# A change to a kernel

A Trainium2 kernel in Tile. Each change is traced through the code before it is run; then its result is given, and at the end why.

## The inputs

From the reference program:

~~~python
D_MODEL = 1024
BATCH = 1
SEQ = 256
DEPTH = 2
CHUNK = 64
Q_BLOCK = 128
HEAD_DIM = 64
N_HEADS_FOX = 6
N_HEADS_SB = 5
N_HEADS_DSA = 5
W_FOX = N_HEADS_FOX * HEAD_DIM
W_SB = N_HEADS_SB * HEAD_DIM
W_DSA = N_HEADS_DSA * HEAD_DIM
KV_LATENT = 128
N_IDX_HEADS = 4
IDX_DIM = 64
TOPK_MAX = 256
ROPE_THETA = 500000.0
ROPE_DIM = HEAD_DIM // 4
D_FF = 2816
N_BRANCH = 3
EPS = 1e-6
D_IN = 3 * W_FOX + N_HEADS_FOX + 3 * W_SB + W_DSA + KV_LATENT + N_IDX_HEADS * IDX_DIM + IDX_DIM + N_IDX_HEADS + N_BRANCH * D_MODEL
SWA_Q_HEADS = 8
SWA_KV_HEADS = 2
SWA_WINDOW = 128
MOBA_HEADS = 8
MOBA_BLOCK = 256
MOBA_TOPK = 3
MOBA_Q_CHUNK = 32
D_FF_2 = 4 * D_MODEL
ROPE_THETA_2 = 10000.0
NORM_EPS = 1e-6
NEG_INF = -1e30
SWA_Q_W = SWA_Q_HEADS * HEAD_DIM
SWA_KV_W = SWA_KV_HEADS * HEAD_DIM
MOBA_W = MOBA_HEADS * HEAD_DIM
IN_SPLITS = [SWA_Q_W, SWA_KV_W, SWA_KV_W, MOBA_W, MOBA_W, MOBA_W, D_MODEL, D_MODEL]
IN_W = int(sum(IN_SPLITS))
_drawn_inputs = setup_inputs
def setup_inputs(seed=0):
    out = dict(first_inputs(seed))
    for name, value in second_inputs(seed + 1).items():
        if name != "x":
            out[name + "_2"] = value
    return out
def setup_inputs(seed=0):
    import zlib
    import numpy as np
    out = dict(_drawn_inputs(seed))
    spreads = {}
    factors = {'g_kv_latent': 7.096,
     'g_idx_k': 3.031,
     'g_ffn2': 4.048,
     'g_final': 2.805,
     'rms_mix_2': 8.0,
     'q_norm_swa_2': 8.0,
     'k_norm_swa_2': 8.0,
     'q_norm_moba_2': 8.0,
     'k_norm_moba_2': 8.0,
     'swa_sinks_2': 8.0}
    for name, (base, spread) in spreads.items():
        noise = np.random.default_rng([zlib.crc32(name.encode()), seed]).standard_normal(out[name].shape)
        drawn = base * np.exp(spread * noise) if base else spread * noise
        out[name] = __import__('jax').numpy.asarray(drawn.astype(out[name].dtype))
    for name, factor in factors.items():
        out[name] = (out[name] * factor).astype(out[name].dtype)
    return out
~~~

## The kernel

This version passes the check below. Parts that the changes do not touch are left out, as marked.

~~~python
from contextlib import ExitStack
import concourse.bass as bass
import concourse.tile as tile
from concourse import mybir
from concourse._compat import with_exitstack
F32 = mybir.dt.float32
F32R = mybir.dt.float32r
BF16 = mybir.dt.bfloat16
I32 = mybir.dt.int32
AF = mybir.ActivationFunctionType
ALU = mybir.AluOpType
AX = mybir.AxisListType
PSUM = bass.MemoryType.PSUM
D = 1024
DFF = 2816
EPS = 1e-6
NEG = -1e30
BLOCKED = -3.0e38
TAKEN = -3.4e38
MAGIC = 12582912.0
NBUF = 8
NRAW = 4
NS8 = 7
NS2 = 18
LEAD = 6
SKEW_2 = 7
SKEW_1 = 6
JOB_GAP = 2
PREP_WAIT = 5
SEL_WAIT = 2
FIRST_GATES = 3
# ... lines 32 to 56 left out
def tile_kernel(ctx: ExitStack, tc: tile.TileContext, a, out, stages=99):
    nc = tc.nc
    V, S, T, G = nc.vector, nc.scalar, nc.tensor, nc.gpsimd
    def pool(name, bufs, **kw):
        return ctx.enter_context(tc.tile_pool(name=name, bufs=bufs, **kw))
    const = pool("const", 1)
    rawp = pool("rawp", NRAW)
    hip = pool("hip", NBUF)
    lop = pool("lop", NBUF)
    s8p = pool("s8p", NS8)
# ... lines 67 to 69 left out
    trp = pool("trp", 5, space=PSUM)
    dram = pool("dram", 1, space=bass.MemoryType.DRAM)
    ctx.enter_context(tc.manual_schedule())
    def slab8(shape, dt=F32):
        return s8p.tile(shape, dt, name="s8", tag="s8")
    spare = []
    def slab4():
        if not spare:
            both = slab8([128, 2, 4, 256])
            spare.append(both[:, 1])
            return both[:, 0]
        return spare.pop()
    def slab2(shape, dt=F32):
        return s2p.tile(shape, dt, name="s2", tag="s2")
    def bank():
        return trp.tile([128, 512], F32, name="tr")
# ... lines 86 to 88 left out
    def bc(ap, shape):
        return ap.to_broadcast(shape)
    def tk(t):
        return slice(t * 128, (t + 1) * 128)
    x = [const.tile([128, D], F32, name=f"x{t}") for t in range(2)]
    ident = const.tile([128, 128], F32, name="ident")
    cols = const.tile([128, NCOLS], F32, name="cols")
# ... lines 96 to 102 stand in the diff
    modd = [dram.tile([12, 512], F32, name=f"modd{l}") for l in range(2)]
# ... lines 104 to 110 stand in the diff
    def setup_late():
        yield 10
        S.activation(csil, cols[:, COLS["c_2"]:COLS["c_2"] + 8], AF.Silu)
        spawn(chores())
        mk = slab2([128, 3, 128])
# ... lines 116 to 118 left out
        for dst, src in ((tri, a["tri"]), (mk, a["masks"]), (rope1, a["rope1"]), (pi, a["pos"]), (inv, bc(a["inv"][None, :], [128, 32]))):
            nc.sync.dma_start(out=dst, in_=src)
            yield 2
        for l in range(2):
            for c, n, nm in ((0, 6, "b_forget"), (8, 8, "swa_sinks_2"), (32, 64, "g_idx_k")):
# ... lines 124 to 130 stand in the diff
        V.tensor_copy(pf, pi)
        w = slab2([128, 3, 2, 32])
        ang, n, nh = w[:, 0], w[:, 1], w[:, 2]
        for t in range(2):
            V.tensor_scalar(ang[:, t], inv, pf[:, t:t + 1], None, op0=ALU.mult)
        for first in (True, False):
            V.tensor_scalar(n, ang, 0.15915494309189535, MAGIC, op0=ALU.mult, op1=ALU.add)
            V.tensor_scalar(n, n, -MAGIC, None, op0=ALU.add)
            if first:
                V.tensor_scalar(nh, n, 1.0 / 4096, MAGIC, op0=ALU.mult, op1=ALU.add)
                V.tensor_scalar(nh, nh, -MAGIC, 4096.0, op0=ALU.add, op1=ALU.mult)
                V.tensor_sub(n, n, nh)
            for c in TWO_PI:
                if first:
                    V.scalar_tensor_tensor(ang, nh, -c, ang, op0=ALU.mult, op1=ALU.add)
                V.scalar_tensor_tensor(ang, n, -c, ang, op0=ALU.mult, op1=ALU.add)
            yield 2
        V.tensor_scalar(nh, ang, 1.5707963267948966, None, op0=ALU.add)
        V.tensor_scalar(n, nh, PI, -6.283185307179586, op0=ALU.is_gt, op1=ALU.mult)
# ... lines 150 to 154 left out
        spawn(launcher())
    chains = []
    jobs = []
    def spawn(gen):
        chains.append([0, gen])
# ... lines 160 to 168 left out
    def launcher():
        while True:
            kind = next((k for k in jobs if k[0]()), None)
            while kind is not None and kind[2]:
                spawn(kind[2].pop(0)())
                yield kind[1]
            if kind is not None:
                jobs.remove(kind)
            yield 1
    def transposes(src, n=128):
        pt = trp.tile([128, 4, 128], F32, name="tr")
        for i, s in enumerate(src):
            T.transpose(pt[:n, i, :], s, ident)
        return pt
    def chunks(src, k):
        return [src[:, i * 128:(i + 1) * 128] for i in range(k)]
    class HT:
        def __init__(self, sizes=None):
            self.q, self.done = {}, set()
            self.at = [(i, j) for i, n in enumerate(sizes or [4] * 8) for j in range(n)]
        def tile(self, i):
            if i not in self.q:
                self.q[i] = slab8([128, 4, 2, 256], F32R)
            return self.q[i][:, :, 0], self.q[i][:, :, 1]
        def put(self, i, t, src, n=4):
            h, l = self.tile(i)
            S.activation(h[:, :n, tk(t)], src, AF.Copy)
            yield 1
            V.tensor_sub(l[:, :n, tk(t)], src, h[:, :n, tk(t)].bitcast(F32))
            self.done |= {(i, j, t) for j in range(n)}
        def ready(self, kc, t):
            return (*self.at[kc], t) in self.done
        def get(self, kc, t, p):
# ... lines 202 to 210 stand in the diff
            self.ps = {}
            self.cols = [(n0, 0, n)] if second is None else [(n0, 0, n // 2), (second, n // 2, n // 2)]
            self.rows = [min(128, K - k) for k in range(0, K, 128)]
        def needs(self, t):
            return (t,)
        def multiply(self, t, ps, k, hi, lo):
            pr = self.rows[k]
            ps = ps[:, :self.n]
            xh, xl = self.h.get(k, t, pr)
# ... lines 220 to 237 stand in the diff
            self.kind, self.A, self.sh, self.gB = kind, A, sh, gB
            self.y = {}
            self.hT = HT()
            w = const.tile([128, 2, 8], F32, name=f"prep{len(preps)}")
# ... lines 242 to 244 left out
        def square(self, t, nh, o=0):
            S.activation(slab2([128, 512], BF16), x[t][:, nh * 512:(nh + 1) * 512], AF.Square, scale=1.0 / 32,
                         accum_out=self.ms[:, t, o + nh:o + nh + 1])
        def rsqrt(self, t):
            ms = self.ms[:, t]
            V.tensor_scalar(ms[:, 0:1], ms[:, 0:1], ms[:, 1:2], EPS, op0=ALU.add, op1=ALU.add)
            G.tensor_tensor(self.r[t], ms[:, 0:1], nhalf[:, 0:1], op=ALU.pow)
        def half(self, t, nh):
# ... lines 253 to 255 left out
            if self.kind == 1:
# ... lines 257 to 259 left out
                yield from self.put(t, nh, xs)
                return
            if self.kind == "final":
                V.tensor_tensor(xs, xs, self.gB[nh], op=ALU.mult)
                self.square(t, nh, 2)
            y = self.y[t, nh] = slab2([128, 512])
            V.tensor_tensor(y, xs, self.A[nh], op=ALU.mult)
# ... lines 267 to 291 left out
        def put(self, t, nh, src):
            pt = transposes(chunks(src, 4))
# ... lines 294 to 330 left out
        ps = bank()
# ... lines 332 to 352 left out
    held = []
# ... lines 354 to 361 left out
    def plan_ffn(l, prep, w_gu, w_down, nxt, before_down=None):
        sizes = [4, 4, 4, 4, 4, 2]
        aT = HT(sizes)
        for j in range(6):
            n, c0 = sizes[j] * 128, sum(sizes[:j]) * 128
            sg = {}
            def silu(t, ps, n=n, sg=sg):
                sg[t] = slab2([128, 512])
                S.activation(sg[t][:, :n], ps[:, :n], AF.Silu, scale=prep.r[t])
                yield
            def mul(t, ps, n=n, sg=sg, j=j):
                act = slab2([128, 512])
                V.scalar_tensor_tensor(act[:, :n], ps[:, :n], prep.r[t], sg.pop(t)[:, :n], op0=ALU.mult, op1=ALU.mult)
                yield ACT_WAIT
                pt = transposes(chunks(act, n // 128))
                yield 1
                yield from aT.put(j, t, pt[:, :n // 128], n // 128)
            def both(t, ps, silu=silu, mul=mul):
                yield from silu(t, ps[:, 0:256])
                yield from mul(t, ps[:, 256:512])
            if n == 256:
                plan.append(Block(w_gu[l], D, c0, 512, prep.hT, both, second=DFF + c0))
            else:
                plan.append(Block(w_gu[l], D, c0, n, prep.hT, silu, skew=SKEW_1 * (j == 0)))
                plan.append(Block(w_gu[l], D, DFF + c0, n, prep.hT, mul))
        if before_down:
            before_down()
        for nh in range(2):
            def add(t, ps, nh=nh):
                xs = x[t][:, nh * 512:(nh + 1) * 512]
                V.scalar_tensor_tensor(xs, ps, 0.5, xs, op0=ALU.mult, op1=ALU.add)
                yield from nxt.half(t, nh)
            if nh and nxt.kind == "final":
# ... lines 395 to 412 stand in the diff
            if sink is None:
                V.tensor_scalar(ngm[:, t:t + 1], mx[:, t:t + 1], sc, None, op0=ALU.mult)
# ... lines 415 to 423 stand in the diff
        yield 1
        if sink is not None:
            V.tensor_add(sm, sm, es)
        V.reciprocal(mx, sm)
        for t, (c0, w) in enumerate(TS):
            V.tensor_scalar(P[:, c0:c0 + w], P[:, c0:c0 + w], mx[:, t:t + 1], None, op0=ALU.mult)
        yield P_WAIT
        pt = transposes(chunks(P, 3))
        yield 1
# ... lines 433 to 456 stand in the diff
            S.activation(hi[:n, h // 2], ps[:n, 0:256], AF.Copy)
            yield 1
            V.tensor_sub(lo[:n, h // 2], ps[:n, 0:256], hi[:n, h // 2].bitcast(F32))
            self.got += len(held)
    def plan_mixer(l, prep, nxt):
        w = a["w_in"][l]
        hT, r = prep.hT, prep.r
        F = {}
        flags = set()
        def rope(v, t, heads):
            s = slab2([128, 2, 6, 16])
            z = v[:, :, 0:16]
            for cs in range(2):
                V.tensor_tensor(s[:, cs, :heads], z, bc(rope1[:, t, cs, None, :], [128, heads, 16]), op=ALU.mult)
            V.tensor_sub(v[:, :, 0:8], s[:, 0, :heads, 0:8], s[:, 1, :heads, 8:16])
            V.tensor_add(v[:, :, 8:16], s[:, 0, :heads, 8:16], s[:, 1, :heads, 0:8])
# ... lines 473 to 478 stand in the diff
            wi = F["wi"][:, t]
            iT = F["iT"]
            I = slab2([128, 512])
            S.activation(I[:, 0:448], ps[:, 0:448], AF.Copy, scale=r[t])
            S.activation(wi[:, 0:4], ps[:, 448:452], AF.Copy, scale=r[t])
            yield 1
            if t == 0:
                for u in range(2):
                    V.tensor_scalar(r8[u], r[u], 0.125, None, op0=ALU.mult)
            jk = slab2([128, 128])
            ms = wi[:, 4:6]
            V.scalar_tensor_tensor(jk, I[:, 0:128], 1.0 / 128, I[:, 0:128], op0=ALU.mult, op1=ALU.mult, accum_out=ms[:, 0:1])
            V.scalar_tensor_tensor(jk[:, :64], I[:, 384:448], 1.0 / 64, I[:, 384:448], op0=ALU.mult, op1=ALU.mult, accum_out=ms[:, 1:2])
            V.tensor_scalar(ms, ms, EPS, None, op0=ALU.add)
            G.tensor_tensor(wi[:, 6:8], ms, nhalf[:, 0:2], op=ALU.pow)
            yield 2
            V.scalar_tensor_tensor(I[:, 384:448], I[:, 384:448], wi[:, 7:8], rowb[:, l, 32:96], op0=ALU.mult, op1=ALU.mult)
            rope(I[:, 128:448].rearrange("p (h d) -> p h d", d=64), t, 5)
            V.tensor_copy(I[:, 448:512], I[:, 384:448])
            yield 2
            pt = transposes(chunks(I, 4))
# ... lines 500 to 506 stand in the diff
        def index_scores():
# ... lines 508 to 531 stand in the diff
            for _ in range(8):
                for t, (c0, wd) in enumerate(TS):
                    m8 = small.tile([128, 8], F32, name="m8")
                    V.max(out=m8, in_=acc[:, c0:c0 + wd])
                    V.match_replace(out=acc[:, c0:c0 + wd], in_to_replace=m8, in_values=acc[:, c0:c0 + wd], imm_value=TAKEN)
                    yield 1
            F["sel"] = slab2([128, 384], BF16)
            V.tensor_scalar(F["sel"], acc, -3.2e38, NEG, op0=ALU.is_gt, op1=ALU.mult)
            yield SEL_WAIT
            flags.add("sel")
        yc = Pairs(5)
        def qc(t, ps):
            Q = slab2([128, 512])
            S.activation(Q[:, 0:320], ps[:, 0:320], AF.Copy, scale=r[t])
            while ("idx", t) not in flags:
                yield 1
# ... lines 548 to 553 stand in the diff
            rk = F["wi"][:, t, 6:7]
            S.activation(Q[:, 320:384], kv[:, 0:64], AF.Copy, scale=rk)
            S.activation(F["vc"][:, t], kv[:, 64:128], AF.Copy, scale=rk)
            yield 1
            rope(Q[:, 0:384].rearrange("p (h d) -> p h d", d=64), t, 6)
            V.tensor_copy(Q[:, 384:448], Q[:, 320:384])
            V.tensor_copy(Q[:, 448:512], Q[:, 320:384])
# ... lines 561 to 588 stand in the diff
            def f(t, ps):
                F[name, t] = slab2([128, 512])
                S.activation(F[name, t][:, :n], ps[:, :n], AF.Copy, scale=r[t])
# ... lines 592 to 620 stand in the diff
            yield from vf(t, ps)
            if t == 0:
                return
            yield 1
            f = small.tile([128, 2, 6], F32, name="f")
            fa = small.tile([128, 2, 6], F32, name="fa")
            for u in range(2):
                V.tensor_add(f[:, u], F["va", u][:, 384:390], rowb[:, l, 0:6])
            yield 2
            S.activation(fa, f, AF.Abs)
            S.activation(fa, fa, AF.Exp, scale=-1.0)
            S.activation(fa, fa, AF.Ln, bias=1.0)
# ... lines 633 to 635 left out
            V.tensor_scalar(f, f, 8.0, None, op0=ALU.mult)
            yield 5
            ps = bank()
            T.matmul(ps[:, 0:6], tri[:, 0:128], f[:, 0], start=True, stop=True)
            T.matmul(ps[:, 8:14], tri[:, 128:256], f[:, 0], start=True, stop=False)
            T.matmul(ps[:, 8:14], tri[:, 0:128], f[:, 1], start=False, stop=True)
# ... lines 642 to 644 left out
            flags.add("c8")
        def qa(t, ps):
            if t == 0:
                F["qe"], F["qo"] = slab4(), slab4()
                G.memset(F["qe"][64:128, 0:3], 0.0)
                G.memset(F["qo"][0:64, 0:3], 0.0)
                G.memset(F["qe"][64:65, 0:3], 1.0)
                G.memset(F["qo"][0:1, 0:3], 1.0)
            z = slab2([128, 384])
            S.activation(z, ps[:, :384], AF.Copy, scale=r[t])
            yield 3
            pt = transposes(chunks(z, 3))
            yield 1
            S.activation(F["qe"][0:64, 0:3, tk(t)], pt[0:64, 0:3], AF.Copy)
            V.tensor_copy(F["qo"][64:128, 0:3, tk(t)], pt[64:128, 0:3])
            flags.add(("qa", t))
        def ka(t, ps):
            if t == 0:
                F["ke"], F["ko"] = slab4(), slab4()
            ze, zo = slab2([128, 3, 128]), slab2([128, 3, 128])
            G.memset(ze[:, :, 64:128], 0.0)
            G.memset(zo[:, :, 0:64], 0.0)
            kv = ps[:, :384].rearrange("p (h e d) -> p h e d", e=2, d=64)
            S.activation(ze[:, :, 0:64], kv[:, :, 0], AF.Copy, scale=r[t])
            S.activation(zo[:, :, 64:128], kv[:, :, 1], AF.Copy, scale=r[t])
            while "c8" not in flags:
# ... lines 671 to 675 left out
            for z, nm in ((ze, "ke"), (zo, "ko")):
                pt = transposes([z[:, i] for i in range(3)])
                yield 1
                S.activation(F[nm][:, 0:3, tk(t)], pt[:, 0:3], AF.Copy)
            flags.add(("ka", t))
# ... lines 681 to 688 stand in the diff
        plan.append(Block(w, D, 1798, 320, hT, value("vb", 320)))
        plan.append(Block(w, D, 2118, 320, hT, qc))
        plan.append(Block(w, D, 768, 390, hT, va))
        plan.append(Block(w, D, 1158, 320, hT, sb_side("qb", r8)))
        plan.append(Block(w, D, 1478, 320, hT, sb_side("kb", r)))
        plan.append(Block(w, D, 0, 384, hT, qa))
# ... lines 695 to 703 stand in the diff
        def gate(i, nh):
            def f(t, ps):
                gates[i, nh, t] = slab2([128, 512])
                S.activation(gates[i, nh, t], ps, AF.Copy, scale=r[t])
                yield
            plan.append(Block(w, D, 2890 + i * D + nh * 512, 512, hT, f))
        for nh in range(2):
# ... lines 711 to 713 left out
            plan_merge(nh, ((yc, a["w_up_dsa"][l], 320, 2), (yb, a["w_up_sb"][l], 320, 1), (ya, a["w_up_fox"][l], 384, 0)), gates, mT)
        for nh in range(2):
            def add(t, ps, nh=nh):
                xs = x[t][:, nh * 512:(nh + 1) * 512]
                V.tensor_add(xs, ps, xs)
                yield from nxt.half(t, nh)
            plan.append(Block(a["w_out"][l], D, nh * 512, 512, mT, add))
        plan.append(busy.clear)
    def plan_merge(nh, branches, gates, mT):
# ... lines 723 to 729 left out
        plan.append(lambda: spawn(sigmoids()))
        for j, (y, wu, K, i) in enumerate(branches):
            def f(t, ps, i=i, j=j):
                g = gates.pop((i, nh, t))
# ... lines 734 to 738 left out
                if j == len(branches) - 1:
                    yield MERGE_WAIT
                    pt = transposes(chunks(mg.pop(t), 4))
# ... lines 742 to 760 left out
    def plan_mix2(l, prep, nxt, F, before_out):
        w = a["w_in_2"][l]
        hT = prep.hT
        flags = set()
# ... lines 765 to 780 left out
        def q_side(name, i):
            def f(t, ps):
                if t == 0:
                    F[name] = slab4()
                    F[name, "r"] = const.tile([128, 2, 2, 8], F32, name=f"{name}r{l}")
                rr = F[name, "r"][:, t]
                z = slab2([128, 512])
                S.activation(z, ps, AF.Copy)
                yield from moments(z, 8, rr[:, 0])
# ... lines 790 to 792 left out
                V.tensor_scalar(rr[:, 1], rr[:, 0], -0.125, None, op0=ALU.mult)
                V.tensor_scalar(rr[:, 0], rr[:, 0], 0.125, None, op0=ALU.mult)
                pt = transposes(chunks(y.rearrange("p h a b -> p (h a b)"), 4))
                yield 1
                S.activation(F[name][:, :, tk(t)], pt, AF.Copy)
                flags.add((name, t))
            return f
        def normed(src, heads, t, i, y):
# ... lines 801 to 803 left out
            S.activation(z, src, AF.Copy)
            yield from moments(z, heads, rr[:, :heads])
            yield 2
            V.tensor_tensor(xn[:, :heads], xn[:, :heads], bc(rr[:, :heads, None], [128, heads, 64]), op=ALU.mult)
# ... lines 808 to 814 stand in the diff
            yield from normed(ps[:, 0:128], 2, t, 1, y[:, 0:2])
            V.tensor_copy(y[:, 4:6], bc(y[:, 0:1], [128, 2, 2, 32]))
            V.tensor_copy(y[:, 6:8], bc(y[:, 1:2], [128, 2, 2, 32]))
# ... lines 818 to 834 stand in the diff
            S.activation(F["vb", t], ps, AF.Copy)
            flags.add(("vb", t))
            yield
# ... lines 838 to 859 stand in the diff
                gates[i, nh, t] = slab2([128, 512])
                S.activation(gates[i, nh, t], ps, AF.Copy)
                yield
            plan.append(Block(w, D, 2304 + i * D + nh * 512, 512, hT, f))
        plan.append(Block(w, D, 0, 512, hT, q_side("qa", 0), skew=SKEW_2))
        plan.append(jobs2)
        plan.append(Block(w, D, 512, 256, hT, ka))
        plan.append(Block(w, D, 1792, 512, hT, vb))
        plan.append(Block(w, D, 768, 512, hT, q_side("qb", 2)))
        plan.append(Block(w, D, 1280, 512, hT, kb))
# ... lines 870 to 873 left out
        for nh in range(2):
            plan_merge(nh, ((ya, a["w_o_swa_2"][l], 512, 0), (yb, a["w_o_moba_2"][l], 512, 1)), gates, mT)
        plan.append(lambda: mod_row(gt, l, 2))
        plan.append(before_out)
        plan_res(a["w_out_2"][l], D, mT, gt, nxt)
        plan.append(busy.clear)
    def plan_res(w, K, hT, gt, nxt, cuts=(0, 512, 1024)):
        for c, e in zip(cuts, cuts[1:]):
            def add(t, ps, c=c, e=e):
                xs = x[t][:, c:e]
                tmp = slab2([128, 512])[:, :e - c]
                V.tensor_tensor(tmp, ps[:, :e - c], gt[c // 512][:, c % 512:c % 512 + e - c], op=ALU.mult)
                V.tensor_add(xs, xs, tmp)
                if nxt == "out":
                    nc.sync.dma_start(out=out[0, tk(t), c:e], in_=xs)
                elif nxt:
                    yield from nxt(t, c // 512)
# ... lines 891 to 893 left out
            plan.append(Block(w, K, c, e - c, hT, add))
    def plan_mlp2(l, prep, gt, nxt, before_down=None, cuts=(0, 512, 1024)):
        for part in range(2):
            uT = HT()
            for j in range(4):
                def up(t, ps, j=j, uT=uT):
                    u = slab2([128, 512])
                    S.activation(u, ps, AF.Relu)
                    S.activation(u, u, AF.Square)
                    yield UP_WAIT
# ... lines 904 to 927 stand in the diff
    F2 = [{}, {}]
    p_ffn = [Prep(1, gcol("g_ffn1", 0))]
    p = p_ffn[0]
    for l in range(2):
# ... lines 932 to 947 left out
        plan_ffn(l, p, a["w_ffn2_gu"], a["w_ffn2_down"], q, (lambda q=q: (plan_tables(0, F2[0]), plan.append(lambda: (mod_row(q.A, 0, 1), mod_row(q.sh, 0, 0))))) if l else None)
        plan.append("stage")
        p = q
    for l in range(2):
        gt = []
        q = Prep(2, [], [])
        plan_mix2(l, p, (lambda t, nh, q=q: q.half(t, nh)), F2[l], lambda l=l, q=q, gt=gt: (mod_row(q.A, l, 4), mod_row(q.sh, l, 3), mod_row(gt, l, 5)))
# ... lines 955 to 993 left out
        raw = rawp.tile([128, 4, 512], F32, name="raw")
# ... lines 995 to 1007 left out
    def emit_split(pi, lo_part):
# ... lines 1009 to 1012 left out
        hi, lo = parts[pi]
# ... lines 1014 to 1048 left out
        for _ in half1:
# ... lines 1050 to 1068 left out
        for _ in half0:
# ... lines 1070 to 1074 left out
    for ui, (pi, t) in enumerate(units):
# ... lines 1076 to 1090 left out
        hi, lo = parts[pi]
# ... lines 1092 to 1096 left out
        if t == 1:
            parts.pop(pi)
            freed += 1
        split_step(min(pi + LEAD, freed + NBUF - 1, len(pieces) - 1))
    for _ in range(60):
        step()
    if stages < 99:
        for t in range(2):
            nc.sync.dma_start(out=out[0, tk(t), :], in_=x[t])
# ... lines 1106 to 1108 left out
def host_arrays(inputs):
# ... lines 1110 to 1113 left out
    for l in range(2):
        for k in ("g_ffn1", "g_mix", "g_ffn2", "g_kv_latent"):
            v = np.asarray(inputs[k])[l].reshape(-1, 128).T
# ... lines 1117 to 1120 left out
    arr["pos"] = np.ascontiguousarray(np.asarray(inputs["positions_2"]).reshape(2, 128).T)
    i = np.arange(128)
    arr["ident"] = np.eye(128, dtype=f32)
    le = (i[:, None] <= i[None, :]).astype(f32)
    arr["tri"] = np.concatenate([le, np.ones((128, 128), f32), -(i[:, None] >= i[None, :]).astype(f32),
# ... lines 1126 to 1133 stand in the diff
    cs = np.stack([np.cos(ang), np.sin(ang)], axis=1).astype(f32)
    cs = np.concatenate([cs, cs], axis=-1)
    arr["rope1"] = np.ascontiguousarray(cs.reshape(2, 128, 2, 16).transpose(1, 0, 2, 3))
    arr["inv"] = (f32(10000.0) ** (-np.arange(32, dtype=f32) / f32(32))).astype(f32)
    return arr
def kernel(**inputs):
    import concourse.bacc as _bacc
    from concourse.bass_utils import run_bass_kernel_spmd as _run
# ... lines 1142 to 1146 left out
    out = nc.dram_tensor("out_0_dram", (1, 256, D), F32, kind="ExternalOutput").ap()
# ... lines 1148 to 1151 left out
~~~

## The check

Each version is built for the chip and then run in the instruction-level simulator with its race detector on. The run must end, and the outputs must be finite and agree with the reference within bounds. A version can fail by a data race, a semaphore race, a deadlock, NaN or inf, wrong values, a read of memory that it has not written, or a refusal by the build. The simulator fills memory that was never written with NaN and refuses most reads of bytes that still belong to an earlier tile. Tile gives a tile its slot at its first write; tiles of one tag take their slots in the order in which the code first writes them, while other ready work may be reordered; a deadlock over slots is found when the kernel is built.

## Change 1, to the kernel above

~~~diff
--- before.py
+++ after.py
@@ -96,7 +96,8 @@
     tri = const.tile([128, 512], F32, name="tri")
     nhalf = const.tile([128, 32], F32, name="nhalf")
     identb = const.tile([128, 128], BF16, name="identb")
-    masks = const.tile([128, 3, 128], BF16, name="masks")
+    masks = const.tile([128, 5, 128], BF16, name="masks")
+    trir = const.tile([128, 2, 128], F32R, name="trir")
     rope1 = const.tile([128, 2, 2, 16], F32, name="rope1")
     sin2 = const.tile([128, 2, 2, 32], F32, name="sin2")
     mods = [dram.tile([12, 512], F32, name=f"mods{l}") for l in range(2)]
@@ -104,7 +105,7 @@
     one = const.tile([128, 32], F32, name="one")
     csil = const.tile([128, 8], F32, name="csil")
     rowb = const.tile([128, 2, 96], F32, name="rowb")
-    CAUSAL, STRICT_T, PREV = 0, 1, 2
+    ZERO, CAUSAL, PREV, STRICT_T = 0, 1, 2, 4
     def gcol(name, l):
         c = COLS[name, l]
         return cols[:, c:c + 8]
@@ -124,7 +125,11 @@
                 nc.sync.dma_start(out=rowb[:, l, c:c + n], in_=row(nm, l, n))
                 yield 2
         yield 8
-        V.tensor_copy(masks, mk)
+        V.memset(masks[:, 0], 0.0)
+        V.tensor_copy(masks[:, 1:3], mk[:, 0:2])
+        V.tensor_copy(masks[:, 3], mk[:, 0])
+        V.tensor_copy(masks[:, 4], mk[:, 2])
+        V.tensor_copy(trir, tri[:, 256:512].rearrange("p (a b) -> p a b", a=2))
         V.tensor_copy(identb, ident)
         for l in range(2):
             V.tensor_scalar(rowb[:, l, 16:24], rowb[:, l, 8:16], -1.0, None, op0=ALU.mult)
@@ -202,9 +207,6 @@
             i, j = self.at[kc]
             q = self.q[i]
             return q[:p, j, 0, tk(t)], q[:p, j, 1, tk(t)]
-        def both(self, kc):
-            i, j = self.at[kc]
-            return self.q[i][:, j]
     class Block:
         def __init__(self, ap, K, n0, n, h, after, skew=0, second=None):
             self.ap, self.K, self.n0, self.n, self.h, self.after, self.skew = ap, K, n0, n, h, after, skew
@@ -220,18 +222,6 @@
             T.matmul(ps, xh, hi, start=(k == 0), stop=False)
             T.matmul(ps, xh, lo, start=False, stop=False)
             T.matmul(ps, xl, hi, start=False, stop=(k == len(self.rows) - 1))
-    class Turned(Block):
-        def needs(self, j):
-            return (0, 1)
-        def multiply(self, j, ps, k, hi, lo):
-            both = self.h.both(k)
-            xh, xl = both[:, 0], both[:, 1]
-            for i in range(2):
-                o = ps[:, i * 256:i * 256 + 256]
-                c = slice((2 * j + i) * 128, (2 * j + i + 1) * 128)
-                T.matmul(o, hi[:, c], xh, start=(k == 0 and i == 0), stop=False, skip_group_check=True)
-                T.matmul(o, hi[:, c], xl, start=False, stop=False, skip_group_check=True)
-                T.matmul(o, lo[:, c], xh, start=False, stop=(k == len(self.rows) - 1), skip_group_check=True)
     plan = []
     class Prep:
         def __init__(self, kind, A=None, sh=None, gB=None):
@@ -395,18 +385,19 @@
                 plan.append(lambda: busy.append(1))
             plan.append(Block(w_down[l], DFF, nh * 512, 512, aT, add))
     TS = ((0, 128), (128, 256))
-    def softmax_head(qT, kT, masked, scale, deliver, sink=None):
-        sp = bank()
-        for t, (c0, w) in enumerate(TS):
-            adds = [m for m in masked if m[0] == t]
-            T.matmul(sp[:, c0:c0 + w], qT[:, tk(t)], kT[:, 0:w], start=True, stop=not adds)
-            for i, (_, o, mw, m) in enumerate(adds):
-                T.matmul(sp[:, c0 + o:c0 + o + mw], identb, m, start=False, stop=(i == len(adds) - 1))
-        yield 1
+    PLAIN = masks[:, CAUSAL], masks[:, ZERO:CAUSAL + 1].rearrange("p a b -> p (a b)")
+    WINDOW = masks[:, CAUSAL], masks[:, PREV:PREV + 2].rearrange("p a b -> p (a b)")
+    def pair_scores(q, kz, n):
+        sp = [bank().rearrange("p (e k) -> p e k", e=2) for _ in range(2)]
+        T.matmul(sp[0][:, :n, 0:128], q[:, tk(0)], kz[:, :n, 0:128], start=True, stop=True)
+        T.matmul(sp[1][:, :n], q[:, tk(1)], kz[:, :n], start=True, stop=True)
+        return [(sp[0][:, e, 0:128], sp[1][:, e]) for e in range(n)]
+    def softmax_head(sp, mask, scale, deliver, sink=None):
         st = small.tile([128, 8], F32, name="st")
         mx, ngm, sm, es = st[:, 0:2], st[:, 2:4], st[:, 4:6], st[:, 6:8]
+        P = slab2([128, 384])
         for t, (c0, w) in enumerate(TS):
-            V.tensor_reduce(mx[:, t:t + 1], sp[:, c0:c0 + w], axis=AX.X, op=ALU.max)
+            V.tensor_tensor_reduce(P[:, c0:c0 + w], sp[t], mask[t], 1.0, -3.0e38, op0=ALU.add, op1=ALU.max, accum_out=mx[:, t:t + 1])
         for t in range(2):
             sc = scale if isinstance(scale, float) else scale(t)[1]
             sc = -sc if isinstance(scale, float) else sc
@@ -415,9 +406,8 @@
             else:
                 V.tensor_scalar(ngm[:, t:t + 1], mx[:, t:t + 1], sc, sink[1], op0=ALU.mult, op1=ALU.min)
         yield 1
-        P = slab2([128, 384])
         for t, (c0, w) in enumerate(TS):
-            S.activation(P[:, c0:c0 + w], sp[:, c0:c0 + w], AF.Exp, bias=ngm[:, t:t + 1],
+            S.activation(P[:, c0:c0 + w], P[:, c0:c0 + w], AF.Exp, bias=ngm[:, t:t + 1],
                          scale=scale if isinstance(scale, float) else scale(t)[0], accum_out=sm[:, t:t + 1])
         if sink is not None:
             S.activation(es, ngm, AF.Exp, bias=sink[0])
@@ -433,24 +423,37 @@
         PT = slab2([128, 384])
         S.activation(PT, pt[:, 0:3].rearrange("p a b -> p (a b)"), AF.Copy)
         yield PT_WAIT
-        yield from deliver(PT)
+        yield from deliver(PT[:, 0:256], PT[:, 256:384])
+    def softmax_pair(h0, n, q, kz, head):
+        sp = pair_scores(q, kz, n)
+        yield 1
+        for e in range(n):
+            spawn(head(h0 + e, sp[e]))
+            yield JOB_GAP
+    def zeroed(kz):
+        G.memset(kz[64:128, :, 0], 0.0)
+        G.memset(kz[0:64, :, 1], 0.0)
+        return kz
+    def put_zeroed(kz, t, pt):
+        S.activation(kz[0:64, :, 0, tk(t)], pt[0:64], AF.Copy)
+        V.tensor_copy(kz[64:128, :, 1, tk(t)], pt[64:128])
     class Pairs(HT):
         def __init__(self, heads):
             super().__init__()
             self.n, self.held, self.got = heads, [], 0
         def ready(self, kc, t):
             return self.got == self.n
-        def put_head(self, h, PT, v0, v1):
-            self.held.append((PT, v0, v1))
+        def put_head(self, h, P0, P1, v0, v1):
+            self.held.append((P0, P1, v0, v1))
             if h % 2 == 0 and h < self.n - 1:
                 return
             held, self.held = self.held, []
             ps = bank()
             halves = [(ps[o:o + 64], *e) for o, e in zip((0, 64), held)]
-            for p, PT, v0, v1 in halves:
-                T.matmul(p[:, 0:256], v0, PT[:, 0:256], start=True, stop=False)
-            for p, PT, v0, v1 in halves:
-                T.matmul(p[:, 128:256], v1, PT[:, 256:384], start=False, stop=True)
+            for p, P0, P1, v0, v1 in halves:
+                T.matmul(p[:, 0:256], v0, P0, start=True, stop=False)
+            for p, P0, P1, v0, v1 in halves:
+                T.matmul(p[:, 128:256], v1, P1, start=False, stop=True)
             n = 64 * len(held)
             hi, lo = self.tile(0)
             yield 1
@@ -473,6 +476,7 @@
         def idx(t, ps):
             if t == 0:
                 F["iT"] = slab4()
+                F["ikz"] = zeroed(slab2([128, 1, 2, 256]))
                 F["wi"] = const.tile([128, 2, 8], F32, name=f"wi{l}")
                 F["wkv"] = slab2([128, 128])
                 nc.sync.dma_start(out=F["wkv"], in_=a["w_kv_up"][l])
@@ -500,7 +504,8 @@
             yield 1
             c = COLS["g_kv_latent", l]
             S.activation(iT[:, 3, tk(t)], pt[:, 0], AF.Copy, scale=cols[:, c:c + 1])
-            S.activation(iT[:, 0:3, tk(t)], pt[:, 1:4], AF.Copy)
+            S.activation(iT[:, 0:2, tk(t)], pt[:, 1:3], AF.Copy)
+            put_zeroed(F["ikz"], t, pt[:, 3:4])
             flags.add(("idx", t))
             if t == 1:
                 spawn(index_scores())
@@ -508,24 +513,22 @@
             yield 1
             iT = F["iT"]
             acc = slab2([128, 384])
-            sps, rls = {}, {}
-            for i in range(6):
-                if i < 4:
-                    o = (i % 2) * 64
-                    sps[i] = bank()
+            for j in range(2):
+                sp = [bank().rearrange("p (e k) -> p e k", e=2) for _ in range(2)]
+                T.matmul(sp[0][:, :, 0:128], iT[:, j, tk(0)], F["ikz"][:, 0, :, 0:128], start=True, stop=True)
+                T.matmul(sp[1], iT[:, j, tk(1)], F["ikz"][:, 0], start=True, stop=True)
+                yield 1
+                rl = slab2([128, 2, 128]), slab2([128, 2, 256])
+                S.activation(rl[0], sp[0][:, :, 0:128], AF.Relu)
+                S.activation(rl[1], sp[1], AF.Relu)
+                yield 1
+                for e in range(2):
                     for t, (c0, wd) in enumerate(TS):
-                        T.matmul(sps[i][:, c0:c0 + wd], iT[o:o + 64, i // 2, tk(t)], iT[o:o + 64, 2, 0:wd], start=True, stop=True)
-                if 1 <= i < 5:
-                    rls[i - 1] = slab2([128, 384])
-                    S.activation(rls[i - 1], sps.pop(i - 1)[:, 0:384], AF.Relu)
-                if i >= 2:
-                    rl = rls.pop(i - 2)
-                    for t, (c0, wd) in enumerate(TS):
-                        A, c = acc[:, c0:c0 + wd], F["wi"][:, t, i - 2:i - 1]
-                        if i == 2:
-                            V.tensor_scalar(A, rl[:, c0:c0 + wd], c, None, op0=ALU.mult)
+                        A, c = acc[:, c0:c0 + wd], F["wi"][:, t, 2 * j + e:2 * j + e + 1]
+                        if j == e == 0:
+                            V.tensor_scalar(A, rl[t][:, e], c, None, op0=ALU.mult)
                         else:
-                            V.scalar_tensor_tensor(A, rl[:, c0:c0 + wd], c, A, op0=ALU.mult, op1=ALU.add)
+                            V.scalar_tensor_tensor(A, rl[t][:, e], c, A, op0=ALU.mult, op1=ALU.add)
                 yield 1
             for t, (c0, wd) in enumerate(TS):
                 V.memset(acc[0:64, c0 + wd - 64:c0 + wd], BLOCKED)
@@ -548,6 +551,7 @@
             if t == 0:
                 F["qcT"] = slab4()
                 F["vc"] = slab2([128, 2, 64])
+                F["kcz"] = zeroed(slab2([128, 1, 2, 256]))
             kv = bank()
             T.matmul(kv[:, 0:128], F["iT"][:, 3, tk(t)], F["wkv"], start=True, stop=True)
             yield 1
@@ -561,28 +565,36 @@
             yield 2
             pt = transposes(chunks(Q, 4))
             yield 1
-            S.activation(F["qcT"][:, :, tk(t)], pt, AF.Copy)
+            S.activation(F["qcT"][:, 0:3, tk(t)], pt[:, 0:3], AF.Copy)
+            put_zeroed(F["kcz"], t, pt[:, 3:4])
             flags.add(("qc", t))
-        def dsa_head(h):
-            o = (h % 2) * 64
-            sel, vc, qcT = F["sel"], F["vc"], F["qcT"]
-            return softmax_head(qcT[o:o + 64, h // 2], qcT[o:o + 64, 3],
-                                [(0, 0, 128, sel[:, 0:128]), (1, 0, 256, sel[:, 128:384])], 0.125,
-                                lambda PT: yc.put_head(h, PT, vc[:, 0], vc[:, 1]))
+        def dsa_pair(h0):
+            sel, vc = F["sel"], F["vc"]
+            return softmax_pair(h0, min(2, 5 - h0), F["qcT"][:, h0 // 2], F["kcz"][:, 0],
+                                lambda h, sp: softmax_head(sp, (sel[:, 0:128], sel[:, 128:384]), 0.125,
+                                                           lambda P0, P1: yc.put_head(h, P0, P1, vc[:, 0], vc[:, 1])))
         yb = Pairs(5)
         r8 = [prep.ms[:, t, 6:7] for t in range(2)]
         def sb_side(name, scale):
             def f(t, ps):
                 if t == 0:
-                    F[name] = slab4()
+                    if name == "qb":
+                        F[name] = zeroed(slab8([128, 3, 2, 256]))
+                    else:
+                        F[name] = slab4()
+                        G.memset(F[name][64:128, 2], 0.0)
                 z = slab2([128, 320])
                 S.activation(z, ps[:, :320], AF.Copy, scale=scale[t])
                 yield 3
                 pt = transposes(chunks(z, 2))
                 T.transpose(pt[:64, 2], z[:, 256:320], ident)
                 yield 1
-                S.activation(F[name][:, 0:2, tk(t)], pt[:, 0:2], AF.Copy)
-                S.activation(F[name][:64, 2, tk(t)], pt[:64, 2], AF.Copy)
+                if name == "qb":
+                    S.activation(F[name][0:64, :, 0, tk(t)], pt[0:64, 0:3], AF.Copy)
+                    V.tensor_copy(F[name][64:128, 0:2, 1, tk(t)], pt[64:128, 0:2])
+                else:
+                    S.activation(F[name][:, 0:2, tk(t)], pt[:, 0:2], AF.Copy)
+                    S.activation(F[name][:64, 2, tk(t)], pt[:64, 2], AF.Copy)
                 flags.add((name, t))
             return f
         def value(name, n):
@@ -592,29 +604,45 @@
                 flags.add((name, t))
                 yield
             return f
-        def sb_head(h):
-            o = (h % 2) * 64
-            q_, k_ = F["qb"][o:o + 64, h // 2], F["kb"][o:o + 64, h // 2]
-            z = bank()
-            T.matmul(z[:, 0:256], k_[:, 0:128], q_[:, 0:256], start=True, stop=False)
-            T.matmul(z[:, 0:128], identb, masks[:, STRICT_T], start=False, stop=False)
-            T.matmul(z[:, 256:384], k_[:, 128:256], q_[:, 128:256], start=False, stop=False)
-            T.matmul(z[:, 256:384], identb, masks[:, STRICT_T], start=False, stop=True)
-            yield 1
-            e = slab2([128, 384])
-            S.activation(e, z[:, 0:384], AF.Abs)
-            S.activation(e, e, AF.Exp, scale=-1.0)
-            S.activation(e, e, AF.Ln, bias=1.0)
+        def sb_pair(h0):
+            n = min(2, 5 - h0)
+            qz, k_ = F["qb"][:, h0 // 2], F["kb"][:, h0 // 2]
+            z = [bank().rearrange("p (e q) -> p e q", e=2) for _ in range(2)]
+            strict = bc(masks[:, STRICT_T, None, :], [128, n, 128])
+            z0, z1 = z[0][:, :n], z[1][:, :n, 0:128]
+            T.matmul(z0, k_[:, 0:128], qz[:, :n], start=True, stop=False)
+            T.matmul(z0[:, :, 0:128], identb, strict, start=False, stop=False)
+            T.matmul(z1, k_[:, 128:256], qz[:, :n, 128:256], start=True, stop=False)
+            T.matmul(z1, identb, strict, start=False, stop=False)
+            yield 1
+            es, his, los = [], [], []
+            for zi, w in ((z0, 256), (z1, 128)):
+                e = slab2([128, 2, w])[:, :n]
+                S.activation(e, zi, AF.Abs)
+                S.activation(e, e, AF.Exp, scale=-1.0)
+                S.activation(e, e, AF.Ln, bias=1.0)
+                es.append(e)
+                yield 1
+            for zi, e, w in ((z0, es[0], 256), (z1, es[1], 128)):
+                hi, lo = (slab2([128, 2, w], F32R)[:, :n] for _ in range(2))
+                V.scalar_tensor_tensor(e, zi, 0.0, e, op0=ALU.max, op1=ALU.add)
+                S.activation(hi, e, AF.Copy)
+                V.tensor_sub(lo, e, hi.bitcast(F32))
+                his.append(hi)
+                los.append(lo)
             yield 2
-            V.scalar_tensor_tensor(e, z[:, 0:384], 0.0, e, op0=ALU.max, op1=ALU.add)
-            yield 1
-            T.matmul(z[:, 0:384], tri[:, 256:384], e, start=False, stop=False, skip_group_check=True)
-            T.matmul(z[:, 128:256], tri[:, 384:512], e[:, 256:384], start=False, stop=True, skip_group_check=True)
-            yield 1
-            at = slab2([128, 384])
-            S.activation(at, z[:, 0:384], AF.Exp)
-            yield 1
-            yield from yb.put_head(h, at, F["vb", 0][:, h * 64:(h + 1) * 64], F["vb", 1][:, h * 64:(h + 1) * 64])
+            for part in (his, los):
+                T.matmul(z0, trir[:, 0], part[0], start=False, stop=False, skip_group_check=True)
+                T.matmul(z1, trir[:, 0], part[1], start=False, stop=part is los, skip_group_check=True)
+                T.matmul(z0[:, :, 128:256], trir[:, 1], part[1], start=False, stop=part is los, skip_group_check=True)
+            yield 1
+            at = slab2([128, 2, 256])[:, :n], slab2([128, 2, 128])[:, :n]
+            S.activation(at[0], z0, AF.Exp)
+            S.activation(at[1], z1, AF.Exp)
+            yield 1
+            for i in range(n):
+                h = h0 + i
+                yield from yb.put_head(h, at[0][:, i], at[1][:, i], F["vb", 0][:, h * 64:(h + 1) * 64], F["vb", 1][:, h * 64:(h + 1) * 64])
         ya = Pairs(6)
         vf = value("va", 390)
         def va(t, ps):
@@ -681,8 +709,8 @@
         def begin():
             busy.append(1)
             S.preload_act_table_set("natural_log_exp_and_others")
-            jobs.append((lambda: "sel" in flags and have("qc")(), JOB_GAP, [lambda h=h: dsa_head(h) for h in range(5)]))
-            jobs.append((have("qb", "kb", "vb"), 3, [lambda h=h: sb_head(h) for h in range(5)]))
+            jobs.append((lambda: "sel" in flags and have("qc")(), 2 * JOB_GAP, [lambda h=h: dsa_pair(h) for h in (0, 2, 4)]))
+            jobs.append((have("qb", "kb", "vb"), 6, [lambda h=h: sb_pair(h) for h in (0, 2, 4)]))
             jobs.append((have("qa", "ka", "va"), JOB_GAP, [lambda h=h: fox_head(h) for h in range(6)]))
         plan.append(begin)
         plan.append(Block(w, D, 2438, 452, hT, idx, skew=SKEW_1))
@@ -695,9 +723,13 @@
         plan.append(Block(w, D, 384, 384, hT, ka))
         def fox_head(h):
             e = "eo"[h % 2]
-            return softmax_head(F["q" + e][:, h // 2], F["k" + e][:, h // 2],
-                                [(0, 0, 128, masks[:, CAUSAL]), (1, 128, 128, masks[:, CAUSAL])], 0.125,
-                                lambda PT: ya.put_head(h, PT, F["va", 0][:, h * 64:(h + 1) * 64], F["va", 1][:, h * 64:(h + 1) * 64]))
+            q, k_ = F["q" + e][:, h // 2], F["k" + e][:, h // 2]
+            sp = bank()
+            for t, (c0, w) in enumerate(TS):
+                T.matmul(sp[:, c0:c0 + w], q[:, tk(t)], k_[:, 0:w], start=True, stop=True)
+            yield 1
+            yield from softmax_head((sp[:, 0:128], sp[:, 128:384]), PLAIN, 0.125,
+                                    lambda P0, P1: ya.put_head(h, P0, P1, F["va", 0][:, h * 64:(h + 1) * 64], F["va", 1][:, h * 64:(h + 1) * 64]))
         def have(*names):
             return lambda: all((n, t) in flags for n in names for t in range(2))
         gates, mT = {}, HT()
@@ -808,7 +840,7 @@
             rotated(xn[:, :heads], heads, t, i, y)
         def ka(t, ps):
             if t == 0:
-                F["ka"] = slab4()
+                F["ka"] = zeroed(slab4().rearrange("p (c e) k -> p c e k", e=2))
                 F["va"] = slab2([128, 2, 128])
             S.activation(F["va"][:, t], ps[:, 128:256], AF.Copy)
             y = slab2([128, 8, 2, 32])
@@ -818,17 +850,17 @@
             yield ROPE_WAIT
             pt = transposes(chunks(y[:, 4:8].rearrange("p h a b -> p (h a b)"), 2))
             yield 1
-            S.activation(F["ka"][:, 0:2, tk(t)], pt[:, 0:2], AF.Copy)
+            put_zeroed(F["ka"], t, pt[:, 0:2])
             flags.add(("ka", t))
         def kb(t, ps):
             if t == 0:
-                F["kb"] = slab4()
+                F["kb"] = zeroed(slab8([128, 4, 2, 256]))
             y = slab2([128, 8, 2, 32])
             yield from normed(ps, 8, t, 3, y)
             yield ROPE_WAIT
             pt = transposes(chunks(y.rearrange("p h a b -> p (h a b)"), 4))
             yield 1
-            S.activation(F["kb"][:, :, tk(t)], pt, AF.Copy)
+            put_zeroed(F["kb"], t, pt)
             flags.add(("kb", t))
         def vb(t, ps):
             F["vb", t] = slab2([128, 512])
@@ -838,22 +870,21 @@
         ya, yb = Pairs(8), Pairs(8)
         def scales(name, h):
             return lambda t: (F[name, "r"][:, t, 0, h:h + 1], F[name, "r"][:, t, 1, h:h + 1])
-        def swa_head(h):
-            o, g = (h % 2) * 64, (h // 4) * 64
-            return softmax_head(F["qa"][o:o + 64, h // 2], F["ka"][o:o + 64, h // 4],
-                                [(0, 0, 128, masks[:, CAUSAL]), (1, 0, 128, masks[:, PREV]), (1, 128, 128, masks[:, CAUSAL])],
-                                scales("qa", h), lambda PT: ya.put_head(h, PT, F["va"][:, 0, g:g + 64], F["va"][:, 1, g:g + 64]),
-                                sink=(rowb[:, l, 8 + h:9 + h], rowb[:, l, 16 + h:17 + h]))
-        def moba_head(h):
-            o = (h % 2) * 64
-            return softmax_head(F["qb"][o:o + 64, h // 2], F["kb"][o:o + 64, h // 2],
-                                [(0, 0, 128, masks[:, CAUSAL]), (1, 128, 128, masks[:, CAUSAL])], scales("qb", h),
-                                lambda PT: yb.put_head(h, PT, F["vb", 0][:, h * 64:(h + 1) * 64], F["vb", 1][:, h * 64:(h + 1) * 64]))
+        def swa_pair(h0):
+            g = (h0 // 4) * 64
+            return softmax_pair(h0, 2, F["qa"][:, h0 // 2], F["ka"][:, h0 // 4],
+                                lambda h, sp: softmax_head(sp, WINDOW, scales("qa", h),
+                                                           lambda P0, P1: ya.put_head(h, P0, P1, F["va"][:, 0, g:g + 64], F["va"][:, 1, g:g + 64]),
+                                                           sink=(rowb[:, l, 8 + h:9 + h], rowb[:, l, 16 + h:17 + h])))
+        def moba_pair(h0):
+            return softmax_pair(h0, 2, F["qb"][:, h0 // 2], F["kb"][:, h0 // 2],
+                                lambda h, sp: softmax_head(sp, PLAIN, scales("qb", h),
+                                                           lambda P0, P1: yb.put_head(h, P0, P1, F["vb", 0][:, h * 64:(h + 1) * 64], F["vb", 1][:, h * 64:(h + 1) * 64])))
         def have(*names):
             return lambda: all((n, t) in flags for n in names for t in range(2))
         jobs2 = lambda: (
-            jobs.append((have("qa", "ka"), JOB_GAP, [lambda h=h: swa_head(h) for h in range(8)])),
-            jobs.append((have("qb", "kb", "vb"), JOB_GAP, [lambda h=h: moba_head(h) for h in range(8)])))
+            jobs.append((have("qa", "ka"), 2 * JOB_GAP, [lambda h=h: swa_pair(h) for h in (0, 2, 4, 6)])),
+            jobs.append((have("qb", "kb", "vb"), 2 * JOB_GAP, [lambda h=h: moba_pair(h) for h in (0, 2, 4, 6)])))
         gates, mT, gt = {}, HT(), []
         def gate(i, nh):
             def f(t, ps):
@@ -904,24 +935,8 @@
                     pt = transposes(chunks(u, 4))
                     yield 1
                     yield from uT.put(j, t, pt)
-                def up_turned(e, ps, j=j, uT=uT):
-                    u = slab2([128, 2, 256])
-                    two = slice(2 * e, 2 * e + 2)
-                    hi, lo = uT.tile(j)
-                    p2 = ps.rearrange("p (i t) -> p i t", i=2)
-                    S.activation(u, p2, AF.Relu)
-                    yield 1
-                    V.scalar_tensor_tensor(u, p2, 0.0, u, op0=ALU.max, op1=ALU.mult)
-                    yield 1
-                    S.activation(hi[:, two], u, AF.Copy)
-                    yield 1
-                    V.tensor_sub(lo[:, two], u, hi[:, two].bitcast(F32))
-                    uT.done |= {(j, 2 * e + i, t) for i in range(2) for t in range(2)}
                 w, c = a["w_up_2"][l], part * 2048 + j * 512
-                if c < 1024:
-                    plan.append(Block(w, D, c, 512, prep.hT, up, skew=SKEW_2 * (c == 0)))
-                else:
-                    plan.append(Turned(w, D, c, 512, prep.hT, up_turned))
+                plan.append(Block(w, D, c, 512, prep.hT, up, skew=SKEW_2 * (c == 0)))
             if part and before_down:
                 before_down()
             plan_res(a["w_down_2"][l][part * 2048:(part + 1) * 2048], 2048, uT, gt, nxt if part else None, cuts if part else (0, 512, 1024))
@@ -1126,8 +1141,8 @@
                                  -np.ones((128, 128), f32)], axis=1)
     m = np.zeros((128, 3, 128), f32)
     m[:, 0][i[None, :] > i[:, None]] = NEG
-    m[:, 1][i[:, None] >= i[None, :]] = NEG
-    m[:, 2][i[None, :] <= i[:, None]] = NEG
+    m[:, 1][i[None, :] <= i[:, None]] = NEG
+    m[:, 2][i[:, None] >= i[None, :]] = NEG
     arr["masks"] = m
     inv1 = f32(500000.0) ** (-np.arange(0, 16, 2, dtype=f32) / f32(16))
     ang = np.arange(256, dtype=f32)[:, None] * inv1[None, :]
~~~

### Trace

1. Hunks in order.
- `masks` grows to [128,5,128] BF16; new `trir` [128,2,128] F32R; indices ZERO 0, CAUSAL 1, PREV 2, STRICT_T 4; setup fills them from `mk` and `tri`.
- `HT.both`, `Turned`, `up_turned` removed; all up blocks become `Block`.
- `softmax_head` takes ready scores and adds the mask in `V.tensor_tensor_reduce` into `P` (tag s2); `pair_scores` takes two `tr` banks; `softmax_pair`, `zeroed`, `put_zeroed` are new; `put_head` takes P0, P1.
- `idx`, `index_scores`: `ikz` (s2), two banks per j.
- `qc`, `dsa_pair`: `kcz` (s2).
- `sb_side`, `sb_pair`: zeroed `qb` (s8), two banks, hi/lo F32R (s2).
- Jobs run per pair; `fox_head` makes its own scores.
- mix2: `ka` zeroed slab4, `kb` zeroed slab8, pair jobs.
- Host masks 1 and 2 swap.

2. Masks. On the host, m0 is causal, m1 is prev, m2 is strict. The copies give slots 0 zero, 1 causal, 2 prev, 3 causal, 4 strict. PLAIN for t=1 is slots 0:2, zero then causal; WINDOW is slots 2:4, prev then causal. Both equal the old add lists. `tri[:, 256:512]` holds only 0 and -1, so the copy into `trir` is exact.

3. Zeroed keys. `ikz`, `kcz`, mix2 `ka` and `kb`: `zeroed` writes [64:128, e=0] and [0:64, e=1]; `put_zeroed` writes the other two quarters for tk(0) and tk(1). Every byte has a writer. With 128 partitions contracted, e=0 selects the even head and e=1 the odd one. Chunk 3 in `idx` is `I[:, 384:512]`, the key twice, so both halves are right. `iT[:, 2]` is no longer written, and j=0,1 never reads it. For dsa h0=4, `qcT[:, 2]` rows 64:128 hold `Q[:, 320:384]`, finite, against zeros; n=1.

4. `put_zeroed` reads one bank from ScalarE (partitions 0:64) and VectorE (64:128). The Trainium skill, "PSUM — Partial Sum Buffer", states that different quadrants of one bank run clean. In `idx` and `qc` the preceding ScalarE copy reads all 128 partitions of `pt`, which overlaps VectorE's quadrants; Tile serializes two engines on the same bank of one tile, and that orders them.

5. Matmul sizes. `sp[1][:, :2]` is 2×256 = 512 fp32, one bank. `sp[0][:, :n, 0:128]` is strided inside one bank. Each has start=True in its own bank. In `fox_head` the second start=True clears bits, not data, and nothing accumulates afterwards, so columns 0:128 survive.

6. `tensor_tensor_reduce`: `sp[t]` is the single PSUM input, and the mask is BF16 in SBUF. Widths are 128 and 256 on both sides. The meaning of the arguments 1.0 and -3.0e38 sits in the builder, and the Trainium skill does not say. Read as scale and seed, `P` receives score plus mask and `mx` the row maximum. Masked entries are near -1e30, and Exp of the scaled value gives 0. `P[:, 0:384]` is fully written before the in-place Exp.

7. `sb_side`, does `qb` have a writer for every byte? `zeroed` covers [64:128, 0:3, 0] and [0:64, 0:3, 1]. ScalarE writes [0:64, 0:3, 0] from `pt[0:64, 0:3]`, with chunk 2 written by `T.transpose(pt[:64, 2], ...)`. VectorE writes [64:128, 0:2, 1]. Region [64:128, 2, 1] has no writer. For h0=4, n=1, so `qz[:, :n]` reads only e=0 and avoids it. `kb` rows 64:128 of chunk 2 get `G.memset(F[name][64:128, 2], 0.0)`, so no NaN meets a zero.

8. `sb_pair` accumulation, n=2. z0 [128,2,256] starts its bank; strict is added on columns 0:128 of each e, where the bits are set. z1 starts its own bank on strided columns; later writes to z1 use the same columns. `z0[:, :, 128:256]` takes `trir[:, 1]` times part[1], the old all-minus-one term. Old e[:, 0:256] maps to es[0] and e[:, 256:384] to es[1]. hi plus lo restores e. The first four matmuls all carry stop=False and no `skip_group_check`, while the old code closed the group with stop=True before ScalarE read z. Now `S.activation(e, zi, AF.Abs)` reads both banks inside an open group. The PSUM page allows a synchronised read of a partial sum in mid-group, and says last_mm has no hardware effect. The flag `skip_group_check` shows that a group check exists; whether it refuses this read is not printed.

9. Operand legality in `sb_pair`. `strict` is a step-0 broadcast as the moving operand; the Trainium skill does not say whether that is refused. The F32R pair `trir`, `hi` has both operands F32R, written by engine copies into F32R tiles. `lo` is written by `tensor_sub` with `hi.bitcast(F32)` after ScalarE's write, ordered by Tile. Each [128,2,256] tile is 2048 bytes, equal to the s2 size.

10. PSUM slots, `trp` has 5. A softmax pair takes 2 banks at tick 0. Head 0 is spawned at tick 1 and head 1 at tick 3; the reduce of head 1 is the last read, freeing both. The next pair arrives at tick 4. Head 0's `pt` comes after two yields and P_WAIT, and `put_head` takes one more bank for two yields. Peak is about 2 + 2 `pt` + 1. `sb_pair` holds 2 banks from tick 0 to tick 5, the next starts at tick 6, and `put_head` takes its bank after the Exp reads. The launcher runs one kind to its end before the next, so overlap arises with tails and with the banks that block epilogues take. A cycle can come from a release that depends on a TensorE instruction issued after a blocked one: the `trir` matmuls are such. During ticks 0 to 5 at most 3 other banks may be held the same way; transposes release through copies that need no later TensorE work, but those copies queue in order on ScalarE. No cycle appears from the printed lines; `step()` is left out.

11. SBUF slots. s2 has 18: `ikz` and `kcz` add long-lived slots, and `sb_pair` holds 2 e + 4 hi/lo, then 2 `at`. Also live: `vc`, `sel`, 2 `vb`, 2 `va`, and possibly gates (FIRST_GATES 3 × 2). That totals 6 + 6 + 6 = 18 with `kcz` freed, before `z`, `ze`, `zo` or dsa tails. The gate timing is left out, so the sum cannot be closed. s8 has 7: in the first mixer hT 2, iT/qcT 1, `qb` 1, kb/qe 1, qo/ke 1, ko 1 make 7, and yc, yb, ya need one each. Before, five slab4 pairs minus a half gave 4 slabs; now 4 + 1. The hT slabs free only after the gate blocks. `ko` is written late, and iT/qcT frees after dsa, so rotation is possible but tight. mix2: hT 2, qa/ka, qb half, `kb`, ya, yb reach 7, depending on `spare` parity.

12. Constants grow by 512 + 1024 bytes per partition; the total cannot be formed.

13. Weighing. Values, masks and coverage of zeroed tiles close. The riskiest new read is `qz[:, :n]` beside the unwritten [64:128, 2, 1], closed by `n = min(2, 5 - h0)`. Open risks by rank: a slot deadlock in s8 or s2 (step 11), then a refusal over the open group, the broadcast operand or the reduce form. None is certain from printed lines, so a pass is forecast with modest confidence.

Verdict before the run: it passes the check (chance of passing: 50 in 100).

### Result

The version deadlocked.

~~~text
DeadlockException: Deadlock detected!
Tile raw_2840 (needed by I-2841, InstDMACopy from kernel.py::1016) is waiting for a slot of tag 'raw' (without tag= or offset=, a tile's tag is its name) of pool 'rawp' (bufs=4); all of that tag's slots are held by raw_2494, raw_2575, raw_2659, raw_2743.
Tile s8_2727 (needed by I-2817, InstActivation from kernel.py::707) is waiting for a slot of tag 's8' (without tag= or offset=, a tile's tag is its name) of pool 's8p' (bufs=7); all of that tag's slots are held by s8_1565, s8_1707, s8_2300, s8_2409, s8_2561, s8_2617, s8_2755.
Tile tr_2862 (needed by I-2864, InstMatmult from kernel.py::613) is waiting for a slot of tag 'tr' (without tag= or offset=, a tile's tag is its name) of pool 'trp' (bufs=5); all of that tag's slots are held by tr_2721, tr_2722, tr_2789, tr_2793, tr_2819.
If the tiles on a line above must be live at the same time, raise bufs= for their tag or give some of them another tag.
  line 1163, in kernel: with tile.TileContext(nc) as tc:
~~~

## Why change 1 failed

Another version passed the same check. Against the failing version:

~~~diff
--- before.py
+++ after.py
@@ -19,8 +19,8 @@
 TAKEN = -3.4e38
 MAGIC = 12582912.0
 NBUF = 8
-NRAW = 4
-NS8 = 7
+NRAW = 3
+NS8 = 8
 NS2 = 18
 LEAD = 6
 SKEW_2 = 7
@@ -611,9 +611,9 @@
             strict = bc(masks[:, STRICT_T, None, :], [128, n, 128])
             z0, z1 = z[0][:, :n], z[1][:, :n, 0:128]
             T.matmul(z0, k_[:, 0:128], qz[:, :n], start=True, stop=False)
-            T.matmul(z0[:, :, 0:128], identb, strict, start=False, stop=False)
+            T.matmul(z0[:, :, 0:128], identb, strict, start=False, stop=True)
             T.matmul(z1, k_[:, 128:256], qz[:, :n, 128:256], start=True, stop=False)
-            T.matmul(z1, identb, strict, start=False, stop=False)
+            T.matmul(z1, identb, strict, start=False, stop=True)
             yield 1
             es, his, los = [], [], []
             for zi, w in ((z0, 256), (z1, 128)):
~~~

The fault is a shortage of `s8` slots. `zeroed(slab8([128, 3, 2, 256]))` gives `qb` a whole slab, where `qb` and `kb` had shared one. With `spare` empty, the halves now pair as `iT`/`qcT`, `kb`/`qe` and `qo`/`ke`, and `ko` opens a further slab.

I-2817 is the copy `S.activation(F[nm][:, 0:3, tk(t)], pt[:, 0:3], AF.Copy)` in `ka`, likely the first write of `ko`. The seven holders are likely two `hT` slabs, `qb`, `kb`/`qe`, `qo`/`ke`, `yc`, and either `yb` or `iT`/`qcT`. `ko` is the eighth.

The `fox_head` jobs that free `qe`, `qo` and `ke` are launched only after `ka` has written `ko`, which the odd heads read, and `hT` is read until the gate blocks. `qb` is freed only when every `sb_pair` has run its score matmuls, but I-2864, the first matmul of a pair, waits for a `tr` slot. Those banks likely wait for ScalarE readers ordered behind I-2817. The `raw` wait is not the fault, since the passing version has fewer `raw` slots; the readers of `raw` are left out and likely stand behind the same stall.

The rule comes from the message: tiles of one tag that are live together must not exceed `bufs`. In the passing kernel `ke` and `ko` shared a slab and the same count was seven.

`NS8 = 8` supplies the missing slot, which is a cure. It is the only line of the repair that adds a slot; the two `stop=True` flags change no tile's lifetime. `NRAW = 3` returns the same 8192 bytes per partition.

On a chip. The build stops while the instructions are being ordered, so no program exists and nothing reaches a chip.

The trace in hindsight. Step 11 counted seven slabs before `yc`, `yb` and `ya`, then closed with "rotation is possible but tight". It took the release of `iT`/`qcT` as enough, but that returns one slot while `yc` and `yb` take two, and apart from `hT` it did not list what frees each other holder. The printed code shows `yc` and `yb` held until `plan_merge`, `hT` until the gate blocks, and `qe`, `qo`, `ke` until `fox_head`, which needs `ko`. That leaves `qb`, whose release needs new `tr` banks.

Step 10 noted that "those copies queue in order on ScalarE" yet found "No cycle", because it never asked whether a ScalarE copy could itself wait for an `s8` slot. Its "from tick 0 to tick 5" is also one short: the yields of `sb_pair` before the Exp reads sum to 1 + 1 + 1 + 2 + 1 = 6, the tick at which the next pair asks for two more banks.

"five slab4 pairs minus a half" is false: eight halves made four slabs, and now seven halves plus `qb` make five.

The passing version keeps `NS2 = 18`, the broadcast `strict` and the reduce form, so those suspicions were not faults in the check. The open group of step 8 does not stand there; whether it is refused is not run.

To carry over. When a change adds or enlarges a long-lived tile in a tag with fixed `bufs`, list the holders at the latest first write and what releases each. If the count exceeds `bufs`, test whether each release needs the waiting write, or a slot of another tag whose readers are ordered behind it on the same engine.
